# A change to a kernel

A Trainium2 kernel in raw Bass. Each change is traced through the code before it is run; then its result is given, and at the end why.

## The inputs

From the reference program:

~~~python
D_MODEL = 1024
BATCH = 1
SEQ = 512
DEPTH = 2
GRID_W = 64
CTX_LEN = 256
HEAD_DIM = 64
N_Q_HEADS = 8
N_KV_HEADS = 2
Q_GROUP = N_Q_HEADS // N_KV_HEADS
ATTN_W = N_Q_HEADS * HEAD_DIM
KV_W = N_KV_HEADS * HEAD_DIM
POOL_WINDOWS = (2, 4, 8, 16)
N_POOL_GROUPS = len(POOL_WINDOWS)
POOL_W = D_MODEL // 2
POOL_GROUP_W = POOL_W // N_POOL_GROUPS
CONV_W = D_MODEL // 2
CONV_K = 31
N_BRANCHES = 3
Q_END = ATTN_W
K_END = Q_END + KV_W
V_END = K_END + KV_W
P_END = V_END + POOL_W
C_END = P_END + 2 * CONV_W
IN_W = C_END + N_BRANCHES * D_MODEL
D_FF = -(-8 * D_MODEL // (3 * 256)) * 256
Q_BLOCK = 128
ROPE_THETA = 10000.0
EPS = 1e-6
kernel_name = 'hybrid_gqa_pool_conformer_prefix_dit'
_drawn_inputs = setup_inputs
def setup_inputs(seed: int = 0) -> dict:
    key = jax.random.key(seed)
    ks = jax.random.split(key, 32)
    f32 = jnp.float32
    D = D_MODEL
    def nrm(k, shape, scale):
        return jax.random.normal(k, shape, f32) * scale
    return {
        'x': nrm(ks[0], (BATCH, SEQ, D), 1.0),
        'c': nrm(ks[1], (BATCH, D), 1.0),
        'ctx': nrm(ks[2], (BATCH, CTX_LEN, D), 1.0),
        'c_ctx': nrm(ks[3], (D,), 1.0),
        'w_ada': nrm(ks[4], (DEPTH, D, 6 * D), 0.5 * D ** -0.5),
        'b_ada': nrm(ks[5], (DEPTH, 6 * D), 0.01),
        'g_pre1': 1.0 + nrm(ks[6], (DEPTH, D), 0.05),
        'g_post1': 1.0 + nrm(ks[7], (DEPTH, D), 0.05),
        'g_pre2': 1.0 + nrm(ks[8], (DEPTH, D), 0.05),
        'g_post2': 1.0 + nrm(ks[9], (DEPTH, D), 0.05),
        'w_in': nrm(ks[10], (DEPTH, D, IN_W), D ** -0.5),
        'q_norm': 1.0 + nrm(ks[11], (DEPTH, HEAD_DIM), 0.05),
        'k_norm': 1.0 + nrm(ks[12], (DEPTH, HEAD_DIM), 0.05),
        'w_attn_o': nrm(ks[13], (DEPTH, ATTN_W, D), ATTN_W ** -0.5),
        'pool_w': nrm(ks[14], (DEPTH, N_POOL_GROUPS, POOL_GROUP_W, POOL_GROUP_W), POOL_GROUP_W ** -0.5),
        'pool_scale': 1.0 + nrm(ks[15], (DEPTH, POOL_W), 0.05),
        'w_pool_o': nrm(ks[16], (DEPTH, POOL_W, D), POOL_W ** -0.5),
        'conv_dw': nrm(ks[17], (DEPTH, CONV_K, CONV_W), CONV_K ** -0.5),
        'conv_b': nrm(ks[18], (DEPTH, CONV_W), 0.01),
        'conv_ln_g': 1.0 + nrm(ks[19], (DEPTH, CONV_W), 0.05),
        'conv_ln_b': nrm(ks[20], (DEPTH, CONV_W), 0.01),
        'w_conv_o': nrm(ks[21], (DEPTH, CONV_W, D), CONV_W ** -0.5),
        'w_out': nrm(ks[22], (DEPTH, D, D), D ** -0.5),
        'w_ffn_in': nrm(ks[23], (DEPTH, D, 2 * D_FF), D ** -0.5),
        'w_ffn_out': nrm(ks[24], (DEPTH, D_FF, D), D_FF ** -0.5),
    }
def setup_inputs(seed=0):
    import zlib
    import numpy as np
    out = dict(_drawn_inputs(seed))
    spreads = {}
    factors = {'ctx': 4.27,
     'b_ada': 2.752,
     'g_post1': 2.727,
     'g_post2': 2.798,
     'q_norm': 8.0,
     'k_norm': 8.0,
     'pool_scale': 3.311,
     'conv_b': 8.0,
     'conv_ln_g': 4.166,
     'conv_ln_b': 28.013}
    for name, (base, spread) in spreads.items():
        noise = np.random.default_rng([zlib.crc32(name.encode()), seed]).standard_normal(out[name].shape)
        drawn = base * np.exp(spread * noise) if base else spread * noise
        out[name] = __import__('jax').numpy.asarray(drawn.astype(out[name].dtype))
    for name, factor in factors.items():
        out[name] = (out[name] * factor).astype(out[name].dtype)
    return out
~~~

## The kernel

This version passes the check below. Parts that the changes do not touch are left out, as marked.

~~~python
from contextlib import ExitStack
import numpy as np
import concourse.bass as bass
from concourse import mybir
F32 = mybir.dt.float32
F32R = mybir.dt.float32r
ACT = mybir.ActivationFunctionType
ALU = mybir.AluOpType
AX = mybir.AxisListType
P = 128
D = 1024
KT = D // P
CTX, LAT = 256, 512
T = CTX + LAT
LAYERS = 2
HD = 64
HEADS = 8
KV = 2
# ... lines 19 to 45 left out
for _phase, _slabs in (
# ... lines 47 to 50 left out
    for _j, _slab in (_slabs.items() if _phase == "p1" else enumerate(_slabs)):
# ... lines 52 to 63 left out
NTOK = 5 * TT + TT * HEADS
# ... lines 65 to 69 left out
def slab_blocks(s):
# ... lines 71 to 76 left out
    for g, n in enumerate(GROUPS):
# ... lines 78 to 80 left out
def build(nc, io, known):
# ... lines 82 to 86 left out
        def up(self, *name):
            self.n += 1
            if name:
                assert name not in noted, name
                noted[name] = (self.name, self.n)
            return self.sem, 1
# ... lines 93 to 95 left out
    def seen(*name):
        if name not in known:
            assert not known, name
            return tallies["rounded"].sem, 1
        tally, value = known[name]
        return tallies[tally].sem, value
    ctx = ExitStack()
    with ctx:
# ... lines 104 to 117 left out
            [("conv_in", [BR, GW], F32), ("conv_acc", [BR, CW], F32)],
            [("conv_norm", [BR, T], F32)],
            [("merged_l", [KT, T], F32R)])
        pt1h, pt1l, acc, ada_near = overlay(
            "region_acc", 4 * KT * T,
            [("pt1h", [6, LAT], F32R), ("pt1l", [6, LAT], F32R)],
# ... lines 124 to 134 stand in the diff
             ("dev_l", [T], F32R)],
            [("pad2", [half // 4], F32), ("conv_h", [BR, T], F32R), ("conv_l", [BR, T], F32R)],
            [("merged_h", [KT, T], F32R)],
            [("mid_h", [KT, T], F32R), ("mid_l", [KT, T], F32R)],
            [("norm_tmp", [KT, T], F32)],
            [("pad3", [half // 4], F32), ("x_again", [KT, T], F32)],
# ... lines 141 to 151 left out
        t1, t2, t3 = (sb(n, [800]) for n in ("t1", "t2", "t3"))
# ... lines 153 to 164 left out
        unit_sum = sb("unit_sum", [HEADS, TT])
# ... lines 166 to 168 left out
        B = psf[:, 2048:3072]
        O = psf[:, 3072:3584]
        DD = psf[:, 3584:4096]
        OD, ODs = psf[:, 3072:4096], (O, DD)
# ... lines 173 to 193 left out
        act_hi = Tally("act_hi")
        act_out = Tally("act_out")
        dve_tmp = Tally("dve_tmp")
        dve_lo = Tally("dve_lo")
        dve_out = Tally("dve_out")
# ... lines 199 to 204 left out
        def at(w, c0, c1):
            return w[:, 256 + c0:256 + c1]
        def units(ly):
            out, b = [], 0
            for h in range(HEADS):
                for q0, nq, nk in ([(CTX, 2, T), (CTX + 2 * P, 2, T)] + ([(0, 1, CTX)] if ly == 0 else [])):
                    out += [(h, q0, nk, q, nq, b) for q in range(nq)]
# ... lines 212 to 217 left out
        tile_bank = {"k": 1, "v": 0, "q0": 0, "q1": 1, "q2": 0, "q3": 1}
        tile_rows = {"k": (acc[:, 0], acc[:, 1], acc[:, 2]), "v": (acc[:, 3],), "q0": (acc[:, 4], acc[:, 5], acc[:, 6]),
                     "q1": (acc[:, 7], t1, t2), "q2": (acc[:, 4], acc[:, 5], acc[:, 6]),
# ... lines 221 to 237 left out
        def value_steps(us):
            todo, out = [], {}
            for u in range(3, len(us) + 3):
                if us[u - 3][3] == us[u - 3][4] - 1:
                    parts = 1 if us[u - 3][2] == CTX else 2
                    todo += [(u - 3, part, parts) for part in range(parts)]
                n = 1 if u < len(us) + 2 else len(todo)
                out[u], todo = todo[:n], todo[n:]
            return out
        def last_unit(us, j):
            return max(u for u, unit in enumerate(us) if unit[0] == 2 * j + 1)
# ... lines 249 to 254 left out
        def q_scale(unit):
            h, q0, nk, q, nq, b = unit
            c = TOK["q"] + (q0 // P + q) * HEADS + h
            return token_rs[:, c:c + HEADS * (q_tiles(unit) - 1) + 1:HEADS]
        def score_tile(u):
            return OD if u == 0 else A[(u + 1) % 2]
        def turned(unit, half):
            n = KT // 2 - 1 if q_tiles(unit) == 1 else CTX // P
            return psf[:, 2048 + LAT * half:2048 + LAT * half + n * P]
        def key_rows(ap, unit, half):
            h, q0, nk, q, nq, b = unit
# ... lines 266 to 273 stand in the diff
        def scaled_tile(n):
            return ns[:, n]
        def factor(ly, st):
            n = T - lo_of(ly)
            c = {"post1": 2048, "post2": 2048, "pre1": 3072, "pre2": 3072 if ly else 2048}[st]
            return psf[:, c:c + n]
# ... lines 280 to 284 left out
        def _(sp):
            total = LAYERS * SLABS
            def spread_inverse_sums(ly):
                lo = lo_of(ly)
                for j in range(BR):
# ... lines 290 to 294 left out
                    sp.wait_ge(inverse_stored, 16 * (HEADS * ly + 2 * j + 2))
                    if j >= 2:
                        sp.wait_ge(*seen("o", ly, j - 2))
                    for p in range(2):
                        row = io["inv"][ly, 2 * j + p:2 * j + p + 1, lo:T].to_broadcast([HD, T - lo])
                        sp.dma_start(inverse_rows(j)[HD * p:HD * (p + 1), lo:T], row).then_inc(inverse_loaded, 16)
# ... lines 301 to 341 left out
        def _(pool):
            def split_run(a, b):
                for s in range(a, b):
                    n = P * slab_blocks(s % SLABS)
                    pool.wait_ge(rounded.sem, s + 1)
                    nc.gpsimd.tensor_tensor(wl[:, s % RING, 0:n], raw[:, s % RAW, 0:n], wh[:, s % RING, 0:n],
                                            ALU.subtract).then_inc(split, 1)
# ... lines 349 to 358 left out
            def add_x(ly, st, lo, k):
# ... lines 360 to 363 left out
                nc.gpsimd.tensor_tensor(x[:, k, lo:T], x_old[:, k, lo:T], acc[:, k, lo:T], ALU.add).then_inc(
                    *pool_norm.up("x", ly, st, k))
            def ff_lows():
                pool.wait_ge(*seen("stat", 0, "pre2"))
                pool.wait_ge(*seen("fh", "shift"))
                nc.gpsimd.tensor_tensor(fl[:, :, 0:2], mod[:, 0, 3 * KT:4 * KT, :], fh[:, :, 0:2],
                                        ALU.subtract).then_inc(*pool_norm.up("fl", "shift"))
                for k in range(KT):
                    pool.wait_ge(*seen("fh", k))
                    pool.wait_ge(*seen("ft", k))
                    nc.gpsimd.tensor_tensor(fl[:, k, 2:2 + T], ns[:, k, :], fh[:, k, 2:2 + T],
                                            ALU.subtract).then_inc(*pool_norm.up("fl", k))
            def lows(ly, st, lo, tiles=range(KT)):
                for k in tiles:
                    pool.wait_ge(*seen("hh", ly, st, k))
                    pool.wait_ge(*seen("tb", ly, st, k))
                    nc.gpsimd.tensor_tensor(hl[:, k, lo:T], scaled_tile(k)[:, lo:T], hh[:, k, lo:T],
                                            ALU.subtract).then_inc(*pool_norm.up("hl", ly, st, k))
# ... lines 382 to 388 left out
            for ly in range(LAYERS):
# ... lines 390 to 393 left out
                for j in range(BR):
                    pool.wait_ge(*seen("free", "pv", ly, us[last_unit(us, j)][5]))
                    pool.wait_ge(inverse_loaded, 16 * (HEADS * ly + 2 * j + 2))
# ... lines 397 to 427 left out
        def _(pe):
# ... lines 429 to 506 left out
                    ins = nc.tensor.matmul(at(B if w == "B" else OD, c0, c1), mat, src(c0, c1), start=True, stop=True)
# ... lines 508 to 573 left out
            for ly in range(LAYERS):
# ... lines 575 to 584 left out
                def head_products(n):
# ... lines 586 to 592 left out
                    col, per = (TOK["k"], 2) if n == "k" else (TOK["q"] + 2 * int(n[1]), HEADS)
# ... lines 594 to 598 left out
                gemm_pair(key_value_pieces(), [(s + i // 4 * 2, s + i // 4 * 2 + 1, i % 4, k) for i, k in enumerate(K_ORDER[ly])],
                          (hh, hl), high_ready, low_ready, after=None if ly else shift_late)
                q_slab("q0")
                head_products("k")
                take("B", "vt", ly)
                pe.wait_ge(*seen("v_rows", ly))
                for k in range(6):
                    ins = nc.tensor.transpose(at(B, k * P, (k + 1) * P), tile_rows["v"][0][:, k * P:(k + 1) * P], ident)
                ins.then_inc(*pe_done.up("vt", ly))
                q_slab("q1")
                spread(0, "k", ly, "k", heads=KV)
                head_products("q0")
# ... lines 611 to 618 left out
                def scores(u):
                    h, q0, nk, q, nq, b = us[u]
# ... lines 621 to 625 left out
                    pieces = ([(0, 0, CTX, 0), (0, CTX, T, CTX)] if nk == T else
                              [(r, 0, CTX, r * CTX) for r in range(2)])
                    for r, c0, c1, to in pieces:
                        for part in range(2):
                            t0 = q0 + (q + r) * P
                            ins = nc.tensor.matmul(
                                at(score_tile(u), to, to + c1 - c0), qs[:, h, t0:t0 + P],
                                kk[:, 2 * (h // 4) + part, c0:c1], start=(part == 0), stop=(part == 1))
                    ins.then_inc(*pe_done.up("scores", ly, u))
                take(1, "cval", ly, 0)
                gemm(A[1], [(s0 + S_CONV + 1, 8)], hh, hl, cols, within={5: lambda: scores(0), 7: lambda: scores(1)})
                def transposes(u):
                    pe.wait_ge(*seen("free", "scores", ly, u))
                    if u == 0:
                        take("B", "turned", ly)
                    n = turned(us[u], 0).shape[1]
                    for half in range(2):
                        take(("B", half), "pt", ly, u, half)
                        for k in range(0, n, P):
                            c = half * n + k
                            ins = nc.tensor.transpose(turned(us[u], half)[:, k:k + P], pr[:, u % 2, c:c + P], ident)
                        ins.then_inc(*pe_done.up("pt", ly, u, half))
                    last_use["B"] = ("pt", ly, u, 1)
                def values(u, part, parts):
                    h, q0, nk, q, nq, b = us[u]
                    if b == 0 and part == 0:
                        take("OD", "pvs", ly)
                        del last_use["OD"]
                    if part == 0:
                        take(("O", b % 2), "pv", ly, b)
                        if b == 0:
                            pe.wait_ge(*seen("tile", ly, "v"))
# ... lines 658 to 668 stand in the diff
                transposes(0)
                for u in range(1, len(us) + 3):
                    if u + 1 < len(us):
                        scores(u + 1)
                    for step in plan.get(u, ()):
                        values(*step)
                    if 2 <= u <= len(us):
                        transposes(u - 1)
                for j in range(1, BR):
# ... lines 678 to 680 left out
                    take(1, "cval", ly, j)
# ... lines 682 to 691 left out
                def pool_product(g):
                    take(1, "pout", ly, g)
                    gemm(A[1], [(s0 + S_STEP["w", g], 1)], dh[:].rearrange("p (a t) -> p a t", a=1),
                         dl[:].rearrange("p (a t) -> p a t", a=1), cols, k_ready=lambda k: seen("dl", ly, g))
                for j in range(KT):
                    branch(0, oh, ol, j, lambda k: seen("ol", ly, k))
# ... lines 698 to 705 left out
                for j in range(KT):
# ... lines 707 to 716 left out
                    gemm(A[1], [(s0 + S_STEP["value", j], 4)], yph, ypl, cols,
                         None if j else lambda k: seen("ypl", ly, k))
                for j in range(KT):
                    branch(2, ych, ycl, j, lambda k: seen("ycl", ly, k))
                for j in range(KT):
                    take(j % 2, "out", ly, j)
                    gemm(A[j % 2], [(s0 + S_OUT + j, 8)], mh, ml, cols,
# ... lines 724 to 734 left out
                for g, nf in enumerate(GROUPS):
# ... lines 736 to 764 left out
        def _(act):
            nxt = [0]
            total = LAYERS * SLABS
            def rounds(s):
                while nxt[0] <= min(s, total - 1):
# ... lines 770 to 774 left out
                    nc.scalar.activation(wh[:, n % RING, 0:nb * P], raw[:, n % RAW, 0:nb * P],
                                         ACT.Copy).then_inc(*rounded.up())
# ... lines 777 to 784 left out
            def first_high():
                act.wait_ge(*seen("spread", 0, "pre1"))
                nc.scalar.activation(t1[:, 0:T], at(A[1], 0, T), ACT.Copy).then_inc(
# ... lines 788 to 811 left out
            def ff_high():
                nc.scalar.activation(fh[:, :, 0:2], mod[:, 0, 3 * KT:4 * KT, :], ACT.Copy).then_inc(
# ... lines 814 to 828 left out
                nc.scalar.activation(x[:, KT - 1, :], factor(0, "pre2"), ACT.Copy).then_inc(*act_out.up("scale"))
# ... lines 830 to 834 left out
            def h_high(ly, st, lo, shift):
                for k in K_ORDER[1]:
                    act.wait_ge(*seen("t", ly, st, k))
                    t = scaled_tile(k)
                    for out, tally, name in ((hh[:, k], act_hi, "hh"), (t, act_tmp, "tb")):
# ... lines 840 to 844 left out
            def y_squares(ly, st, lo, j, src, scale):
                if j >= 2:
                    act.wait_ge(*seen("yadd", ly, st, j - 2))
                nc.scalar.activation((t1, t2)[j % 2][:, lo:T] if j else t3[:, lo:T], src, ACT.Square,
                                     scale=scale).then_inc(*act_tmp.up("ysq", ly, st, j))
            def y_gain_squares(ly, st, lo, j):
# ... lines 851 to 853 left out
                nc.scalar.activation(gsq[:, j % 2, lo:T] if j else at(B, lo, T), acc[:, j, lo:T],
                                     ACT.Square).then_inc(*act_out.up("gsq", ly, st, j))
            def y_gained(ly, st, lo, j, src, which):
                if st == "post2":
                    act.wait_ge(*seen("ysq", ly, st, j))
                for c0, c1, s in chunks(lo):
                    ins = nc.scalar.activation(acc[:, j, c0:c1], src[:, c0 - lo:c1 - lo], ACT.Copy,
# ... lines 861 to 872 left out
            for ly in range(LAYERS):
# ... lines 874 to 881 left out
                def evict(name, gain_col, l0):
# ... lines 883 to 885 left out
                    nc.scalar.activation(scaled[:, l0:T], at(w, l0, T), ACT.Copy,
                                         scale=vec[:, ly, gain_col:gain_col + 1]).then_inc(
                        *act_out.up("free", "gemm", ly, name))
                def q_high(name):
                    act.wait_ge(*seen("roped", ly, name))
                    j, scaled = int(name[1]), tile_rows[name][1]
                    for p in range(2):
                        ins = nc.scalar.activation(qs[64 * p:64 * p + 64, 2 * j + p, lo:T],
                                                   scaled[64 * p:64 * p + 64, lo:T], ACT.Copy)
                    ins.then_inc(*act_hi.up("hi", ly, name))
                rounds(s0 + S_KV + RING + 1)
                act.wait_ge(used, s0 + S_KV + 4)
                evict("k", V_KN, 0)
                result_of(s0 + S_Q)
# ... lines 900 to 907 stand in the diff
                for kv in range(KV):
                    for p in range(2):
                        ins = nc.scalar.activation(kk[64 * p:64 * p + 64, 2 * kv, :],
                                                   tile_rows["k"][1][64 * kv:64 * kv + 64, 0:T], ACT.Copy)
                ins.then_inc(*act_hi.up("hi", ly, "k"))
                q_high("q0")
                result_of(s0 + S_Q + 2)
                act.wait_ge(*seen("tile", ly, "q0"))
# ... lines 916 to 923 left out
                root("q", HEADS * TT, ly, "q", scale=1.0 / HD)
                nc.scalar.activation(t1[:, lo:T], at(A[0], lo, T), ACT.Tanh, scale=0.5).then_inc(
                    *act_out.up("free", "cgate", ly, 0))
                q_high("q3")
                us = units(ly)
                def exponentials(u):
                    h, q0, nk, q, nq, b = us[u]
# ... lines 931 to 933 left out
                    n, c, t = q_tiles(us[u]), 2 * (u % 8), q0 // P + q
                    for r in range(n):
                        nc.scalar.activation(pr[:, u % 2, r * nk:(r + 1) * nk],
                                             at(score_tile(u), r * nk, (r + 1) * nk), ACT.Exp,
                                             bias=ust[:, 1, c + r:c + r + 1], scale=q_scale(us[u])[:, r:r + 1],
                                             accum_out=unit_sum[:, h, t + r:t + r + 1]).then_inc(
# ... lines 940 to 948 stand in the diff
                if ly:
                    act.wait_ge(x_stored, 16 * KT)
                plan = value_steps(us)
                for u in range(1, len(us) + 4):
                    if u < len(us):
                        exponentials(u)
                    if u <= len(us):
                        b = us[u - 1][5]
                        if us[u - 1][3] == 0 and b >= 4:
                            act.wait_ge(*seen("pv", ly, b - 4))
                        for half in range(2):
                            act.wait_ge(*seen("pt", ly, u - 1, half))
                            nc.scalar.activation(key_rows(pt(b)[0], us[u - 1], half), by_key(turned(us[u - 1], half)),
                                                 ACT.Copy).then_inc(*act_hi.up("pth", ly, u - 1, half))
                    for v, part, parts in plan.get(u, ()):
                        if part == parts - 1:
                            h, q0, nk, q, nq, b = us[v]
                            o_out(b, h, q0)
                def o_high(j):
                    act.wait_ge(*seen("o", ly, j))
                    nc.scalar.activation(oh[:, j, lo:T], o_raw[:, j, lo:T], ACT.Copy).then_inc(
# ... lines 970 to 975 stand in the diff
                    nc.scalar.activation(t1[:, lo:T], at(A[0], lo, T), ACT.Tanh, scale=0.5).then_inc(
                        *act_out.up("free", "cgate", ly, j))
                    if j == 1:
                        o_high(BR - 1)
                    result_of(s0 + S_CONV + 2 * j + 1)
                def branch(b):
                    for j in range(KT):
# ... lines 983 to 986 left out
                        tt = (t1, t3)[j % 2]
                        nc.scalar.activation(tt[:, lo:T], at(A[0], lo, T), ACT.Tanh, scale=0.5).then_inc(
                            *act_out.up("free", "gate", ly, b, j))
                        rounds(s + RING)
                        if b == 2:
                            act.wait_ge(*seen("macc", ly, j))
                            nc.scalar.activation(mh[:, j, lo:T], acc[:, j, lo:T], ACT.Copy).then_inc(
                                *act_hi.up("mh", ly, j))
                act.wait_ge(*seen("free", "cval", ly, BR - 1))
                branch(0)
                def pool_tanh(j):
                    result_of(s0 + S_STEP["gate", j])
                    if j < 2:
                        act.wait_ge(*seen("dl", ly, 0))
                    else:
                        act.wait_ge(*seen("free", "value", ly, 1, j - 2))
                    nc.scalar.activation((t1, t3)[j % 2][:, lo:T], at(A[0], lo, T), ACT.Tanh, scale=0.5).then_inc(
                        *act_out.up("free", "gate", ly, 1, j))
                for kind, g in POOL_ORDER[:9]:
# ... lines 1006 to 1009 left out
                    if kind == "u":
                        act.wait_ge(*(seen("dev", ly, g + 1) if g < BR - 1 else seen("pads", ly)))
                        for c0, c1, s in cols:
                            u0 = UC if s else UL
                            ins = nc.scalar.activation(t1[:, u0:u0 + c1 - c0], at(A[0], c0, c1), ACT.Copy)
                        ins.then_inc(*act_out.up("free", "pin", ly, g))
# ... lines 1016 to 1019 left out
                        for c0, c1, s in cols:
                            u0 = UC if s else UL
                            ins = nc.scalar.activation(dh[:, c0:c1], d[:, u0:u0 + c1 - c0], ACT.Copy)
                        ins.then_inc(*act_hi.up("dh", ly, g))
                    else:
                        nc.scalar.activation(yph[:, g, lo:T], at(A[1], lo, T), ACT.Copy,
                                             scale=vec[:, ly, V_PS + g:V_PS + g + 1]).then_inc(
                            *act_hi.up("yph", ly, g))
# ... lines 1028 to 1043 left out
                def ln_act(j):
# ... lines 1045 to 1054 left out
                    nc.scalar.activation(ych[:, j, lo:T], ct[:, j, lo:T], ACT.Copy, scale=0.5).then_inc(
# ... lines 1056 to 1092 left out
                for g, nf in enumerate(GROUPS):
                    for f in range(f0, f0 + nf):
                        s = s0 + FF_IN[g] + 2 * (f - f0)
                        if ly:
# ... lines 1097 to 1099 left out
                            nc.scalar.activation(t1[:, lo:T], at(A[0], lo, T), ACT.Tanh, scale=0.5).then_inc(
                                *act_tmp.up("fth", ly, f))
                        else:
# ... lines 1103 to 1108 left out
                            nc.scalar.activation(t1[:, lo:T], t2[:, lo:T], ACT.Tanh, scale=0.5).then_inc(
# ... lines 1110 to 1112 left out
                        nc.scalar.activation(midh[:, f - f0, lo:T], t3[:, lo:T], ACT.Copy, scale=0.5).then_inc(
# ... lines 1114 to 1120 left out
                    for j in range(KT):
                        result_of(s0 + FF_OUT[g] + j)
                        if g == 0:
                            nc.scalar.activation(acc[:, j, lo:T], at(A[j % 2], lo, T), ACT.Copy).then_inc(
# ... lines 1125 to 1139 left out
        def _(dve):
# ... lines 1141 to 1150 left out
            def y_add(ly, st, lo, j):
                dve.wait_ge(*seen("ysq", ly, st, j))
                if j:
                    v.tensor_tensor(t3[:, lo:T], t3[:, lo:T], (t1, t2)[j % 2][:, lo:T], ALU.add).then_inc(
# ... lines 1155 to 1249 left out
            def last_residual(ly, st, lo):
                dve.wait_ge(*seen("spread", ly, st))
                for k in range(KT):
                    post_scale(ly, st, lo, k)
                    if k not in pool_last:
                        dve.wait_ge(*dve_tmp.ago())
                        v.tensor_tensor(x[:, k, lo:T], x[:, k, lo:T], acc[:, k, lo:T], ALU.add).then_inc(
                            *dve_tmp.up("x", ly, st, k))
            def modulation(ly, g):
                m = mod[:, ly, 8 * g:8 * g + 8, :]
                b = vec[:, ly, V_BADA + 8 * g:V_BADA + 8 * g + 8]
                for s in range(2):
                    v.tensor_tensor(m[:, :, s], m[:, :, s], b, ALU.add).then_inc(*dve_out.up())
                dve.wait_ge(*dve_out.ago())
# ... lines 1264 to 1292 left out
            link(v.scalar_tensor_tensor(out=silu_c[:].rearrange("p a b -> p (a b)"),
                                        in0=silu_c[:].rearrange("p a b -> p (a b)"), scalar=1.0,
                                        in1=cvec[:].rearrange("p a b -> p (a b)"), op0=ALU.add, op1=ALU.mult),
# ... lines 1296 to 1299 left out
            v.tensor_scalar(scale_b[:], vec[:, 0, V_BADA + KT:V_BADA + 2 * KT], 1.0, None, ALU.add).then_inc(
                *dve_tmp.up())
            total = scaled_tile(0)
            for k in range(1, KT):
                dve.wait_ge(*seen("sq", k))
                link(v.tensor_tensor(total, total, scaled_tile(k), ALU.add), dve_tmp, "sq_sum", k)
# ... lines 1306 to 1310 left out
            def scale_tile(k):
# ... lines 1312 to 1315 left out
                v.tensor_scalar(gain[:, 0, 0, k, :], mod[:, 0, ADA_PE + k, :], scale_b[:, k:k + 1], vec[:, 0, g:g + 1],
                                ALU.add, ALU.mult).then_inc(*dve_out.up("gain", k))
            def by_token_factor(k):
                dve.wait_ge(*seen("free", "spread", 0, "pre1"))
                v.tensor_tensor(x[:, k, :], x[:, k, :], t1[:, 0:T], ALU.mult).then_inc(*dve_out.up("xn", k))
# ... lines 1321 to 1325 left out
            for ly in range(LAYERS):
# ... lines 1327 to 1329 left out
                def turn(name, l0):
                    _, scaled, other = tile_rows[name]
                    dve.wait_ge(*seen("rot", ly, name))
                    if name == "k":
                        variance("k", 0, 2 * TT, HD, ly, "k")
                    if name == "q3":
                        variance("q", lo // P * HEADS, (TT - lo // P) * HEADS, HD, ly, "q")
                    v.tensor_tensor(other[:, l0:T], at(OD, l0, T), sin[:, l0:T], ALU.mult).then_inc(
                        *dve_out.up("free", "rot", ly, name))
                    link(v.tensor_tensor(scaled[:, l0:T], scaled[:, l0:T], cos[:, l0:T], ALU.mult), dve_tmp)
                    dve.wait_ge(*dve_out.ago())
                    link(v.tensor_tensor(scaled[:, l0:T], scaled[:, l0:T], other[:, l0:T], ALU.add), dve_tmp,
                         *(() if name == "k" else ("roped", ly, name)))
                def q_low(name):
                    dve.wait_ge(*seen("hi", ly, name))
                    j, scaled = int(name[1]), tile_rows[name][1]
                    for a in range(2):
                        v.tensor_tensor(qs[64 - 64 * a:128 - 64 * a, 2 * j + a, lo:T], scaled[64 * a:64 * a + 64, lo:T],
                                        qs[64 * a:64 * a + 64, 2 * j + a, lo:T], ALU.subtract).then_inc(
                            *(dve_lo.up("tile", ly, name) if a else dve_lo.up()))
                noted[("stat", ly, "q")] = noted[("stat", ly, "q3")]
                dve.wait_ge(used, s0 + S_KV + 4)
                if ly == 0:
                    dve.wait_ge(tables_loaded, 16)
                for piece, c0, c1, _, _ in reversed(key_value_pieces()[1]):
                    if c0 == 0:
                        dve.wait_ge(*seen("free", "gemm", ly, "k"))
                    v.tensor_copy(tile_rows["v"][0][:, c0:c1], piece).then_inc(
# ... lines 1358 to 1366 stand in the diff
                link(v.tensor_tensor(scaled[:, 0:T], scaled[:, 0:T], at(B, 0, T), ALU.mult), dve_tmp, "roped", ly, "k")
                noted[("free", "spread", ly, "k")] = noted[("roped", ly, "k")]
                turn("q0", lo)
                dve.wait_ge(*seen("hi", ly, "k"))
                for a in range(2):
                    for p in range(2):
                        ins = v.tensor_tensor(kk[64 * p:64 * p + 64, 2 * a + 1, :], scaled[64 * a:64 * a + 64, 0:T],
                                              kk[64 * a:64 * a + 64, 2 * a, :], ALU.subtract)
                        ins.then_inc(*(dve_lo.up("tile", ly, "k") if a and p else dve_lo.up()))
                q_low("q0")
                us = units(ly)
                def biases(u):
                    h, q0, nk, q, nq, b = us[u]
# ... lines 1380 to 1382 left out
                    link(v.reduce_max(row_max, at(score_tile(u), 0, n * nk).rearrange("p (r k) -> p r k", k=nk), AX.X),
# ... lines 1384 to 1390 left out
                    turn(name, lo)
                    if name == "q3":
                        biases(0)
                    q_low(name)
                biases(1)
                dve.wait_ge(*seen("free", "cgate", ly, 0))
# ... lines 1397 to 1403 stand in the diff
                        ph, pl = pt(us[u - 2][5])
                        for half in range(2):
                            dve.wait_ge(*seen("pth", ly, u - 2, half))
                            v.tensor_tensor(key_rows(pl, us[u - 2], half), by_key(turned(us[u - 2], half)),
                                            key_rows(ph, us[u - 2], half), ALU.subtract).then_inc(
                                *dve_lo.up("free", "pt", ly, u - 2, half))
                        for j in range(BR):
# ... lines 1411 to 1416 stand in the diff
                        *dve_lo.up("ol", ly, j))
                for j in range(BR - 1):
                    o_low(j)
                a0 = 0 if lo == 0 else GL - HALF
                for p0, p1 in ([(0, GC)] if lo == 0 else []) + [(GL - HALF, GL), (GL + LAT, GW)]:
                    v.memset(cg[:, :, p0:p1], 0.0).then_inc(*dve_tmp.up())
                dve.wait_ge(*dve_tmp.ago())
                def tap(j, t, shift):
                    w = vec[:, ly, V_DW + j * TAPS + t:V_DW + j * TAPS + t + 1]
                    src = cg[:, j, shift + a0:shift + CW]
                    return v.scalar_tensor_tensor(out=taps_of(ly, j), in0=src, scalar=w, in1=taps_of(ly, j),
                                                  op0=ALU.mult, op1=ALU.add)
                FIRST = TAPS - 5 * (KT // 2)
                for j in range(BR):
# ... lines 1431 to 1433 left out
                    for c0, c1, s in cols:
                        g0 = GC if s else GL
                        if j == 0:
                            v.tensor_copy(cg[:, j, g0:g0 + c1 - c0], t3[:, c0:c1]).then_inc(*dve_out.up())
                            continue
                        ins = v.scalar_tensor_tensor(out=cg[:, j, g0:g0 + c1 - c0], in0=t1[:, c0:c1], scalar=1.0,
                                                     in1=at(A[1], c0, c1), op0=ALU.add, op1=ALU.mult)
                        ins.then_inc(*(dve_out.up() if s else dve_out.up("free", "cval", ly, j)))
                    dve.wait_ge(*dve_out.ago())
# ... lines 1443 to 1448 left out
                def merge(b, j):
                    dve.wait_ge(*seen("free", "gate", ly, b, j))
                    dve.wait_ge(used, s0 + (S_STEP["value", j] + 1 if b == 1 else (S_P0, None, S_P2)[b] + 2 * j + 2))
                    tt, dst, name = (t1, t3)[j % 2], acc[:, j, lo:T], ("free", "value", ly, b, j)
                    if b == 0:
                        v.scalar_tensor_tensor(out=dst, in0=tt[:, lo:T], scalar=1.0, in1=at(A[1], lo, T),
                                               op0=ALU.add, op1=ALU.mult).then_inc(*dve_out.up(*name))
                        return
                    link(v.scalar_tensor_tensor(out=t2[:, lo:T], in0=tt[:, lo:T], scalar=1.0, in1=at(A[1], lo, T),
                                                op0=ALU.add, op1=ALU.mult), dve_out, *name)
                    link(v.tensor_tensor(dst, dst, t2[:, lo:T], ALU.add), dve_tmp,
                         *(("macc", ly, j) if b == 2 else ()))
                    if b == 2:
                        dve.wait_ge(*seen("mh", ly, j))
                        v.tensor_tensor(ml[:, j, lo:T], dst, mh[:, j, lo:T], ALU.subtract).then_inc(
                            *dve_lo.up("ml", ly, j))
# ... lines 1465 to 1472 left out
                dve.wait_ge(*dve_out.ago())
                link(v.memset(t1[:, UC + CTX:UL], 0.0), dve_tmp, "taps", ly)
                if lo == 0:
                    v.memset(t1[:, 0:UC], 0.0).then_inc(*dve_tmp.up())
                link(v.memset(t1[:, UL + LAT:UW], 0.0), dve_tmp, "pads", ly)
                b0 = 0 if lo == 0 else UL - 8
                for kind, g in POOL_ORDER[:9]:
                    if kind == "gate":
                        continue
                    if kind == "w":
                        dve.wait_ge(*seen("yph", ly, g))
                        v.scalar_tensor_tensor(out=ypl[:, g, lo:T], in0=at(A[1], lo, T),
                                               scalar=vec[:, ly, V_PS + g:V_PS + g + 1], in1=yph[:, g, lo:T],
                                               op0=ALU.mult, op1=ALU.subtract).then_inc(
                            *dve_lo.up("free", "pout", ly, g))
                        noted[("ypl", ly, g)] = noted[("free", "pout", ly, g)]
                        continue
                    dve.wait_ge(*seen("free", "pin", ly, g))
                    link(v.tensor_tensor(t2[:, b0 + 1:UW], t1[:, b0:UW - 1], t1[:, b0 + 1:UW], ALU.add), dve_tmp)
# ... lines 1492 to 1510 left out
                    dve.wait_ge(*seen("dh", ly, g))
                    for c0, c1, s in cols:
                        u0 = UC if s else UL
                        ins = v.tensor_tensor(dl[:, c0:c1], d[:, u0:u0 + c1 - c0], dh[:, c0:c1], ALU.subtract)
                        ins.then_inc(*(dve_lo.up() if s else dve_lo.up("dl", ly, g)))
                    dve.wait_ge(*dve_lo.ago())
# ... lines 1517 to 1523 left out
                def ln_centre():
# ... lines 1525 to 1527 left out
                    for j in range(BR):
                        v.tensor_tensor(cy[j], cy[j], ca[1], ALU.subtract).then_inc(*dve_tmp.up("cc", ly, j))
# ... lines 1530 to 1536 left out
                def ln_scale():
                    dve.wait_ge(*seen("spread", ly, "conv"))
                    for j in range(BR):
                        v.tensor_tensor(cy[j], cy[j], at(B, lo, T), ALU.mult).then_inc(*dve_tmp.up("cn", ly, j))
                    noted[("free", "spread", ly, "conv")] = noted[("cn", ly, BR - 1)]
                def ln_silu(j):
# ... lines 1543 to 1545 left out
                    dve.wait_ge(*seen("ych", ly, j))
                    v.scalar_tensor_tensor(out=ycl[:, j, lo:T], in0=cy[j], scalar=0.5, in1=ych[:, j, lo:T],
                                           op0=ALU.mult, op1=ALU.subtract).then_inc(*dve_lo.up("ycl", ly, j))
# ... lines 1549 to 1579 left out
                for g, nf in enumerate(GROUPS):
                    for f in range(f0, f0 + nf):
# ... lines 1582 to 1591 left out
                        else:
                            dve.wait_ge(used, s + 1)
                            v.tensor_copy(ff_bias[:, 0, :], at(A[0], -2, 0)).then_inc(*dve_out.up())
# ... lines 1595 to 1597 left out
                            v.scalar_tensor_tensor(out=t2[:, lo:T], in0=t1[:, lo:T], scalar=1.0, in1=t2[:, lo:T],
                                                   op0=ALU.add, op1=ALU.mult).then_inc(*dve_tmp.up())
                            dve.wait_ge(used, s + 2)
                            v.tensor_copy(ff_bias[:, 1, :], at(A[1], -2, 0)).then_inc(*dve_out.up())
# ... lines 1602 to 1609 left out
                        dve.wait_ge(*seen("midh", ly, f))
                        v.scalar_tensor_tensor(out=midl[:, f - f0, lo:T], in0=t3[:, lo:T], scalar=0.5,
                                               in1=midh[:, f - f0, lo:T], op0=ALU.mult,
                                               op1=ALU.subtract).then_inc(*dve_lo.up("midl", ly, f))
                        dve.wait_ge(*dve_lo.ago())
# ... lines 1615 to 1744 left out
~~~

## The check

Each version is built for the chip and then run in the instruction-level simulator with its race detector on. The run must end, and the outputs must be finite and agree with the reference within bounds. A version can fail by a data race, a semaphore race, a deadlock, NaN or inf, wrong values, a read of memory that it has not written, or a refusal by the build. The simulator fills memory that was never written with NaN and refuses most reads of bytes that still belong to an earlier tile. The race detector takes semaphore waits and drains, with what follows from them, as order. Queue order serves between TensorE's matmuls and transposes, except in the row-tile case below; on another engine it does not order a compute instruction's write after an earlier compute instruction's read, whatever the distance. It also counts as data races, when nothing orders them, two engines on one PSUM bank and 32-partition quadrant, reads included; two matmuls from different row tiles of one tiling mode into one bank and quadrant; and two Pool instructions in which different Q7 cores both read or both write the same 16 partitions, the cores being counted from each operand's start partition. A wait on an engine's compute instruction covers its earlier compute instructions. Most reads of SBUF or PSUM bytes last written under another tensor's name are refused, padding included.

## Change 1, to the kernel above

~~~diff
--- before.py
+++ after.py
@@ -124,11 +124,11 @@
             [("acc", [KT, T], F32)],
             [("ada_near", [ADA_SLOTS // 2, KT * P], F32)])
         half = 4 * KT * T
-        (qs, kk, vh, vl, pr, o_raw, pad1, oh, ol, yph, ypl, dh, dl, pad2, ych, ycl, mh, midh, midl,
+        (qs, kk, vv, pr, o_raw, pad1, oh, ol, yph, ypl, dh, dl, pad2, ych, ycl, mh, midh, midl,
          ns, pad3, xm, pad5, ada_far) = overlay(
             "region_m", 2 * half,
-            [("q_split", [HEADS, T], F32R), ("k_split", [2 * KV, T], F32R), ("v_h", [6, P], F32R),
-             ("v_l", [6, P], F32R), ("probs", [2, T], F32)],
+            [("q_split", [HEADS, T], F32R), ("k_split", [2 * KV, T], F32R), ("v_split", [6, KV, P], F32R),
+             ("probs", [2, T], F32)],
             [("o_raw", [BR, 2 * T], F32)],
             [("pad1", [half // 4], F32), ("o_h", [BR, T], F32R), ("o_l", [BR, T], F32R)],
             [("pool_h", [BR, T], F32R), ("pool_l", [BR, T], F32R), ("dev_h", [T], F32R),
@@ -266,8 +266,12 @@
             if q_tiles(unit) == 2:
                 return ap[:, 0:CTX // P, half * P:(half + 1) * P]
             return ap[:, 3 * half:3 * half + 3, q * P:(q + 1) * P]
+        def group_columns(ap, g):
+            return ap.rearrange("p (k c) -> p k c", c=P)[:, :, HD * g:HD * (g + 1)]
         def by_key(ap):
             return ap.rearrange("p (k q) -> p k q", q=P)
+        def low_half(b):
+            return t1[0:HD, 2 * P * (b % 2):2 * P * (b % 2 + 1)]
         def inverse_rows(j):
             return ada_raw[:, j % 2]
         pool_last, pool_adds = (0, 2, 4, 6), (4, 5, 6, 7)
@@ -658,11 +662,10 @@
                     pe.wait_ge(*seen("free", "pt", ly, u, part if parts == 2 else 1))
                     ph, pl = pt(b)
                     share = nk // P // parts
-                    d0 = HD * (h // 4)
                     for k in range(part * share, (part + 1) * share):
-                        for n, (v, p) in enumerate(((vh, ph), (vh, pl), (vl, ph))):
-                            ins = nc.tensor.matmul(ODs[b % 2][0:HD, 0:2 * P], v[:, k, d0:d0 + HD], p[:, k, :],
-                                                   start=(k == 0 and n == 0), stop=(k == nk // P - 1 and n == 2))
+                        for n, p in enumerate((ph, pl)):
+                            ins = nc.tensor.matmul(ODs[b % 2][:, 0:2 * P], vv[:, k, h // 4, :], p[:, k, :],
+                                                   start=(k == 0 and n == 0), stop=(k == nk // P - 1 and n == 1))
                     if part == parts - 1:
                         ins.then_inc(*pe_done.up("pv", ly, b))
                 plan = value_steps(us)
@@ -900,8 +903,9 @@
                 evict("q0", V_QN, lo)
                 root("k", 2 * TT, ly, "k")
                 act.wait_ge(*seen("vt", ly))
-                nc.scalar.activation(vh[:].rearrange("p a b -> p (a b)"), at(B, 0, T),
-                                     ACT.Copy).then_inc(*act_hi.up("vh", ly))
+                for g in range(KV):
+                    nc.scalar.activation(vv[:, :, g, 0:HD], group_columns(at(B, 0, T), g), ACT.Copy).then_inc(
+                        *(act_hi.up("vh", ly) if g else act_hi.up()))
                 result_of(s0 + S_Q + 1)
                 evict("q1", V_QN, lo)
                 act.wait_ge(*seen("roped", ly, "k"))
@@ -940,9 +944,9 @@
                             *(act_out.up("free", "scores", ly, u) if r == n - 1 else act_out.up()))
                 def o_out(b, h, q0):
                     act.wait_ge(*seen("pv", ly, b))
-                    p = HD * (h % 2)
-                    nc.scalar.activation(o_raw[p:p + HD, h // 2, q0:q0 + 2 * P], ODs[b % 2][0:HD, 0:2 * P],
-                                         ACT.Copy).then_inc(*act_out.up("free", "pv", ly, b))
+                    act.wait_ge(*(seen("free", "pv", ly, b - 2) if b >= 2 else seen("free", "cval", ly, 0)))
+                    nc.scalar.activation(low_half(b), ODs[b % 2][HD:P, 0:2 * P], ACT.Copy).then_inc(
+                        *act_out.up("low_half", ly, b))
                 exponentials(0)
                 result_of(s0 + S_CONV + 1)
                 act.wait_ge(*seen("tile", ly, "q3"))
@@ -970,6 +974,7 @@
                         *act_hi.up("oh", ly, j))
                 for j in range(BR - 1):
                     o_high(j)
+                act.wait_ge(*seen("free", "pv", ly, us[-1][5]))
                 for j in range(1, BR):
                     result_of(s0 + S_CONV + 2 * j)
                     act.wait_ge(*seen("free", "cval", ly, j - 1))
@@ -1358,9 +1363,10 @@
                         *dve_out.up(*(("v_rows", ly) if c0 == 0 else ("free", "gemm", ly, "v"))))
                 turn("k", 0)
                 dve.wait_ge(*seen("vh", ly))
-                v.tensor_tensor(vl[:].rearrange("p a b -> p (a b)"), at(B, 0, T),
-                                vh[:].rearrange("p a b -> p (a b)"), ALU.subtract).then_inc(
-                    *dve_lo.up("free", "vt", ly))
+                for g in range(KV):
+                    ins = v.tensor_tensor(vv[:, :, g, HD:P], group_columns(at(B, 0, T), g), vv[:, :, g, 0:HD],
+                                          ALU.subtract)
+                    ins.then_inc(*(dve_lo.up("free", "vt", ly) if g else dve_lo.up()))
                 noted[("tile", ly, "v")] = noted[("free", "vt", ly)]
                 dve.wait_ge(*seen("spread", ly, "k"))
                 scaled = tile_rows["k"][1]
@@ -1397,7 +1403,8 @@
                 dve.wait_ge(used, s0 + S_CONV + 2)
                 v.scalar_tensor_tensor(out=t3[:, lo:T], in0=t1[:, lo:T], scalar=1.0, in1=at(A[1], lo, T),
                                        op0=ALU.add, op1=ALU.mult).then_inc(*dve_out.up("free", "cval", ly, 0))
-                for u in range(1, len(us) + 2):
+                plan = value_steps(us)
+                for u in range(1, len(us) + 5):
                     if 2 <= u < len(us):
                         biases(u)
                     if 2 <= u <= len(us) + 1:
@@ -1411,6 +1418,14 @@
                             if u - 2 == last_unit(us, j):
                                 sums = unit_sum[:, 2 * j:2 * j + 2, lo // P:TT]
                                 v.reciprocal(sums, sums).then_inc(*dve_out.up("inverse", ly, j))
+                    for done, part, parts in plan.get(u - 1, ()):
+                        if part == parts - 1:
+                            h, q0, nk, q, nq, b = us[done]
+                            dve.wait_ge(*seen("low_half", ly, b))
+                            p = HD * (h % 2)
+                            v.tensor_tensor(o_raw[p:p + HD, h // 2, q0:q0 + 2 * P], ODs[b % 2][0:HD, 0:2 * P],
+                                            low_half(b), ALU.add).then_inc(
+                                *dve_out.up("free", "pv", ly, b))
                 def o_low(j):
                     dve.wait_ge(*seen("oh", ly, j))
                     v.tensor_tensor(ol[:, j, lo:T], o_raw[:, j, lo:T], oh[:, j, lo:T], ALU.subtract).then_inc(
~~~

### Trace

1. Diff, hunk by hunk.
 - Overlay: `v_h`, `v_l` become one `v_split [6, KV, P]` F32R in region_m.
 - Helpers: `group_columns` (64 columns per key tile) and `low_half(b)` (t1, partitions 0-63, 256 columns by b%2).
 - PE `values`: two products per k instead of three, 128 stationary columns, output on all 128 partitions of bank 6 or 7.
 - ACT: the V high copy is split by g.
 - ACT `o_out`: copies partitions 64-127 of the product to t1, posts "low_half" on act_out, and waits on "free pv" b-2 or "free cval" 0.
 - ACT: a wait on the last "free pv" before the conv tanh loop.
 - DVE: the V low subtract is split by g.
 - DVE: the attention loop is extended to len(us)+4, with a `plan`.
 - DVE: a new add writes o_raw and posts "free pv" on dve_out.

2. Overlay bytes. half = 4·8·768 = 24576. q_split takes 24576, k_split 12288, v_split 6·2·128·4 = 6144, probs 6144; the sum is 49152 = 2·half. Both old V tensors also took 6144 together, so probs keeps its offset. The name list loses one name, as does the group. Space closes.

3. Who writes vv before PE reads it? ACT writes `vv[:, :, g, 0:HD]` for g = 0, 1; DVE writes `vv[:, :, g, HD:P]`. at(B,0,T) is psf columns 2304-3071, viewed as [6,128] and cut to [6,64], which matches the destination. Each `vv[:, k, g, :]` is therefore fully written under its own name. DVE waits "vh", posted at g=1, and that wait covers g=0. "tile v" is the g=1 DVE increment, which PE waits for at b=0. The operands are one PSUM and one SBUF input, so the PSUM page's limit of one PSUM tensor input on VectorE is kept.

4. Does ACT now write bytes that only DVE used to write (the old v_l span), too early? ACT waits "vt". That PE post follows PE's wait on "v_rows", a DVE post that covers all earlier DVE work, and follows the KV gemm, which takes high and low inputs of every k from ACT and Pool. So earlier DVE readers, and Pool's work up to its `lows`, are behind it. The DMA traffic of this span is left out; the printed chain shows no open reader.

5. Matmul algebra. Rows 0-63 collect vh·(ph+pl), rows 64-127 vl·(ph+pl). Start is at k=0, n=0 and stop at the last k, n=1. Adding the halves gives the old three terms plus vl·pl, which is tiny and correct. The zero region becomes bank 6 or 7 over four quadrants. Could something live in the upper quadrants? Unit 0's scores sat in OD, and `take("OD", "pvs", ly)` precedes the first product. The groups of b=0 and b=1 lie in different banks, so neither clears the other's bits.

6. The plan by hand, layer 0: units 0,1 are b0; 2,3 are b1; 4 is b2; five units per head, 40 in all. out[4]=(1,0), out[5]=(1,1), out[6]=(3,0), out[7]=(3,1), out[8]=(4,0,1), out[9]=(6,0). At the end out[40]=(36,1), out[41]=(38,0), out[42]=(38,1) and (39,0,1). DVE handles plan[u-1], so plan[42] falls at u=43, and range(1, 45) reaches it. Layer 1: 32 units, out[34] holds (31,0) and (31,1), and DVE meets them at u=35, inside range(1, 37). Every block gets its add; the spare last trip is empty.

7. Can the three queues block each other? DVE's trip u ends by waiting for low_half from ACT's trip u-1. ACT's trip u-1 needs biases(u-1) from DVE's trip u-1, and PE's transposes(u-2) and values of PE's trip u-1. Those values concern units u-4 or older, whose "free pt" is posted by DVE's trip u-2 or earlier.
 Start of b2 at PE u=8 needs "free pv" 0, posted in DVE trip 6. Start of b3 at u=9 needs b1, posted in DVE trip 8, which needs PE trip 7 (scores(8), values(3,1)) and ACT trip 7. At the end b23 at u=42 needs b21, ended at u=40 and posted in DVE trip 41, which needs ACT trip 40. Layer 1: b+2 starts at 8+2b, free in DVE trip 6+2b. Every arrow points backwards, so no cycle.
 In ACT, `o_out` for b2 at u=8 needs b0, done in DVE trip 6; b23 at trip 42 needs trip 41. That closes too.

8. t1 as scratch. Before b0 and b1, t1 holds the cgate tanh, read by DVE for "free cval" 0; ACT waits for that, which also orders its own earlier write. t1 has 800 columns and low_half ends at 512. For b≥2, "free pv" b-2 is DVE's read of the same 256 columns, and that read followed "low_half" b-2, so both the write-after-read and the write-after-write are covered.
 The next writer is the j=1 tanh into `t1[:, lo:T]`. The new line `act.wait_ge(*seen("free", "pv", ly, us[-1][5]))` stands before it and covers all adds. Does q3 still use t1? The tanh already overwrote t1 before `q_high("q3")`, so q3's rows cannot be there. DVE's later memsets of t1 come after `dve.wait_ge(*dve_out.ago())`, on the tally the adds post.

9. o_raw lies over q_split: row j spans heads 2j and 2j+1, and its first 768 words are head 2j's queries. An add for h=2j at q0 destroys exactly the query columns of that block. It follows low_half, then pv b, and PE issued that block's scores earlier in its in-order queue. For h=2j+1 the same columns of head 2j are long consumed, on partitions 64-127. No score reads them later.

10. Consumers of "free pv". Pool waits for the last block of head 2j+1 before scaling o_raw; the post now sits on the instruction that writes o_raw, so it still means the data is there. PE's `take(("O", b % 2), "pv", ly, b)` needs both reads of the bank finished: DVE's add is after ACT's copy through low_half. The body of `take` is left out; the name is unchanged.

11. Bank sharing. ACT reads quadrants 2 and 3, then DVE reads 0 and 1, ordered anyway; PE meanwhile writes the other bank. For operand legality, ACT copies from start partition 64 to 0, a shift the kk copies also make; DVE has PSUM in0, SBUF in1 at partition 0, and an fp32 SBUF output at p = 0 or 64, so there is no two-SBUF-quadrant case.

12. o_h and o_l later overlie kk, vv and probs. ACT's `o_high` follows its last wait on pv, so PE has finished with all three; DVE's `o_low` waits on "oh". Tallies stay one engine each: act_out from ACT, dve_out from DVE, and "low_half" is unique per (ly, b).

13. Weighing. No fault is found. The riskiest new access is ACT's reuse of t1, closed by the waits on "free cval" 0, "free pv" b-2 and the last "free pv". The remaining doubt is in the left-out `take` and the DMA lines over region_m. The forecast is a pass.

Verdict before the run: it passes the check (chance of passing: 87 in 100).

### Result

The version passed the check. It also gave the right result on a Trainium2 chip.

## Why change 1 passed

A near version failed with a data race:

~~~text
RaceCondition: Single-core race (core 0)
WRITE(t1) without proper synchronization with prior op READ(t1) which is DVE instruction #288, but this WRITE is only synchronized with DVE instructions through #287.
Prior Instruction I-17256 : DVE TensorTensor wait:S[act_out]>=78 out=[dt.float32@o_raw_set+398336:[[6144, 64], [1, 256]]] in=[dt.float32@ps_set+3072:[[4096, 64], [1, 256]], dt.float32@t1_set:[[800, 64], [1, 256]]] op=AluOpType.add  update:S[dve_out]++1
Current Instruction I-14407 : ACT Activation wait:S[dve_out]>=24 out=[dt.float32@t1_set:[[800, 128], [1, 768]]] in=[dt.float32@ps_set+256:[[4096, 128], [1, 768]], 0, 0.5, 0] func=ActivationFunctionType.Tanh  update:S[act_out]++1
~~~

From that version to this one:

~~~diff
--- before.py
+++ after.py
@@ -975,4 +975,5 @@
                 for j in range(BR - 1):
                     o_high(j)
+                act.wait_ge(*seen("free", "pv", ly, us[-1][5]))
                 for j in range(1, BR):
                     result_of(s0 + S_CONV + 2 * j)
~~~

The place easiest to break is the end of t1's use as scratch. `o_out` copies the upper 64 partitions of a product into `low_half(b)`, which is `t1[0:HD, ...]`; DVE's new add reads it. ACT later writes `t1[:, lo:T]` with the conv tanh for j = 1.

Within the loop, the wait on "free pv" b-2 orders each reuse, but it leaves the last two blocks uncovered: in layer 0, block 23 waits only for block 21. The line `act.wait_ge(*seen("free", "pv", ly, us[-1][5]))` covers both remaining adds.

The near version lacks that line. Its message names the pair: a DVE add reading 64 partitions of t1, and an ACT Tanh writing all 128 with 768 columns. The output offset 398336 is partition 64, word 5120, hence o_raw row 3, column 512: head 7, block 22 of layer 0. ACT was ordered only through DVE #287, the add being #288.

By the stated check, only waits, drains and what follows from them order two engines; the architecture page likewise has engines synchronise through semaphores alone. In the version before the change, `o_out` wrote o_raw directly, so t1 had no such reader.

The trace in hindsight. The forecast was right. Step 8 decided it: it found the tanh as t1's next writer and closed it with the wait on the last "free pv", the very line whose absence raced. The recounts agree: 49152 bytes in the overlay, 40 and 32 units, `out[42]` read by DVE at u=43, and block 23 waiting for block 21. Steps 10 and 4 left the body of `take` and the DMA traffic over region_m open because those lines are left out; the simulator's pass settles them for the check, and the chip run gave the right result.

To carry over. When a change lends an existing buffer to a loop as scratch between two engines, check the first writer after the loop: a reuse wait that trails by two blocks leaves the last two reads without an order.
